# A change to a kernel

A Trainium2 kernel in raw Bass. Each change is traced through the code before it is run; then its result is given, and at the end why.

## The inputs

From the reference program:

~~~python
D_MODEL = 1024
BATCH = 1
SEQ = 256
DEPTH = 2
GRID_W = 64
CTX_LEN = 256
EPS = 1e-6
ROPE_THETA = 10000.0
Q_BLOCK = 128
D_MIX = D_MODEL
DA_HEADS = 4
DA_QK = 32
DA_V = 2 * DA_QK
DA_WIDTH = DA_HEADS * DA_V
DA_IN = 2 * DA_HEADS * 2 * DA_QK + DA_HEADS * DA_V
SSD_HEADS = 8
SSD_P = 64
SSD_INNER = SSD_HEADS * SSD_P
SSD_GROUPS = 2
SSD_STATE = 64
SSD_CONV = 3
SSD_CHUNK = 128
SSD_CONV_DIM = SSD_INNER + 2 * SSD_GROUPS * SSD_STATE
SSD_IN = SSD_INNER + SSD_CONV_DIM + 2 * SSD_HEADS
MLA_HEADS = 4
MLA_Q_RANK = 256
MLA_KV_RANK = 128
MLA_NOPE = 64
MLA_ROPE = 32
MLA_V = 64
MLA_WIDTH = MLA_HEADS * MLA_V
MLA_IN = MLA_Q_RANK + MLA_KV_RANK + MLA_ROPE
MLA_SCALE = (MLA_NOPE + MLA_ROPE) ** -0.5
IN_WIDTH = DA_IN + SSD_IN + MLA_IN
N_EXPERTS = 16
N_GROUPS = 4
TOP_K = 2
D_EXPERT = 512
kernel_name = 'hybrid_dit_diffattn_ssd_mla_moe'
~~~

The reference program's inputs, by name, type and shape:

~~~text
x: float32 [1, 256, 1024]
c: float32 [1, 1024]
ctx: float32 [1, 256, 1024]
c_ctx: float32 [1024]
norm_mix_g: float32 [2, 1024]
norm_ffn_g: float32 [2, 1024]
w_mod: float32 [2, 1024, 6144]
b_mod: float32 [2, 6144]
w_in: float32 [2, 1024, 2480]
w_out: float32 [2, 1024, 1024]
da_lambda: float32 [2, 4, 32]
da_subln_g: float32 [2, 64]
ssd_conv_w: float32 [2, 3, 768]
ssd_conv_b: float32 [2, 768]
ssd_dt_bias: float32 [2, 2, 8]
ssd_a_log: float32 [2, 2, 8]
ssd_d: float32 [2, 8]
ssd_norm_g: float32 [2, 512]
mla_q_norm_g: float32 [2, 256]
mla_kv_norm_g: float32 [2, 128]
mla_w_uq: float32 [2, 256, 384]
mla_w_ukv: float32 [2, 128, 512]
router_w: float32 [1024, 16]
router_bias: float32 [16]
exp_w_gate: float32 [2, 16, 1024, 512]
exp_w_up: float32 [2, 16, 1024, 512]
exp_w_down: float32 [2, 16, 512, 1024]
final_norm_g: float32 [1024]
~~~

## The kernel

This version passes the check below. Parts that the changes do not touch are left out, as marked.

~~~python
import math
from contextlib import ExitStack
import numpy as np
import concourse.bass as bass
from concourse import mybir
ALU = mybir.AluOpType
ACT = mybir.ActivationFunctionType
F32 = mybir.dt.float32
I32 = mybir.dt.int32
BF16 = mybir.dt.bfloat16
AX = mybir.AxisListType
P = 128
DM = 1024
KT = DM // P
NCTX, NLAT = 256, 256
T = NCTX + NLAT
TT = T // P
DEPTH = 2
GRID_W = 64
EPS = 1e-6
DA_H, DA_QK, DA_V = 4, 32, 64
SSD_H, SSD_P, SSD_N, SSD_INNER = 8, 64, 64, 512
# ... lines 23 to 27 left out
NE, NG, DE = 16, 4, 512
# ... lines 29 to 34 left out
B_DTB, B_ALOG, B_D, B_LAM, B_RB, NB = 0, 16, 32, 40, 168, 184
C_ID, C_MF, C_MB, C_ROT, C_COS, C_SIN, C_MROT, C_MCOS, C_MSIN, C_PE, C_PG, C_IOTA, C_TOK, NCONST = (
# ... lines 37 to 51 left out
def shape_constants():
# ... lines 53 to 63 left out
    rows = NLAT // GRID_W
# ... lines 65 to 88 left out
def state_steps(layer):
    return [(0, 0, 1), (1, 1, 0), (0, 1, 2), (1, 0, 3), (0, 2, 3), (1, 3, 2)]
# ... lines 91 to 96 left out
    for i, first in enumerate(heavy):
# ... lines 98 to 114 left out
def z_after(layer, n):
    tiles = {1: 0, 3: 1, 5: 2} if layer == 0 else {1: 2, 3: 3}
    return tiles.get(n)
# ... lines 118 to 124 left out
def hybrid_dit_kernel(nc, consts, x, c, ctx, c_ctx, norm_mix_g, norm_ffn_g, w_mod, b_mod, w_in, w_out, da_lambda,
# ... lines 126 to 128 left out
    with ExitStack() as stack:
        def sb(name, *shape, dtype=F32):
            return stack.enter_context(nc.sbuf_tensor(name, list(shape), dtype))
        sems = {}
        def S(name, layer=None):
            key = name if layer is None else f"{name}_{layer}"
            if key not in sems:
                sems[key] = stack.enter_context(nc.semaphore(key))
            return sems[key]
        FIRST_T = [0, 2]
        cst = sb("cst", P, NCONST)
        ident = cst[:, C_ID:C_ID + P]
        tri = [cst[:, C_MF:C_MF + P], cst[:, C_MB:C_MB + P]]
# ... lines 142 to 147 left out
        bcast = sb("bcast", P, DEPTH, NB)
# ... lines 149 to 157 left out
        rt = sb("rt", P, 12, TT, NE)
# ... lines 159 to 172 left out
        xbc = take(6 * T).rearrange("p (m t) -> p m t", t=T)
# ... lines 174 to 178 left out
        v_ml = take(TT * 256).rearrange("p (t n) -> p t n", n=256)
        b_tok = take(TT * P).rearrange("p (t n) -> p t n", n=P)
        state = take(2 * TT * 256).rearrange("p (d t n) -> p d t n", d=2, n=256)
        tmp_at = at[0]
        ew = take(2 * 1024).rearrange("p (d h i) -> p d h i", d=2, i=P)
        xdt = take(2 * 512).rearrange("p (d n) -> p d n", d=2)
        gm = take(512).rearrange("p (d g i) -> p d g i", d=2, i=P)
# ... lines 186 to 191 stand in the diff
        probs_t = take(1024, tmp_at + 3072).rearrange("p (b k q) -> p b k q", b=2, q=P)
        stats = take(4 * 64, tmp_at + 4096).rearrange("p (s u m) -> p s u m", s=4, m=2)
        o_sb = take(512, tmp_at + 4352).rearrange("p (k n) -> p k n", n=256)
        o_sq = take(256, tmp_at + 4864)
        latent = take(3 * T, tmp_at).rearrange("p (m t) -> p m t", t=T)
        latent_sq = take(3 * T, tmp_at + 3 * T).rearrange("p (m t) -> p m t", t=T)
        r_lat = take(2 * T, tmp_at + 6 * T).rearrange("p (m t) -> p m t", t=T)
# ... lines 199 to 221 left out
        ps = stack.enter_context(nc.psum_tensor("ps", [P, 8, 512], F32))
# ... lines 223 to 229 left out
        after = [("in", 1, n, 0) for n in ("x", "bcv", "dtm", "qk", "z")] + [("out", 1, n, 0) for n in range(2)]
# ... lines 231 to 249 left out
        def first_column(layer, name, m):
            return P * FIRST_T[layer] if (name, m) in (("xbc", 5), ("lat", 0), ("lat", 1)) else 0
        def squares_of(name):
            return squares if name.endswith("ffn") else u
        NORMS = ["0mix", "0ffn", "1mix", "1ffn", "final"]
        eights = {n: 8 * i for i, n in enumerate(NORMS)}
        squares_base = dict(zip(NORMS, (0, 8, 16, 16 + TT - FIRST_T[0], 24 + TT - FIRST_T[0])))
        ready_base = dict(zip(NORMS, (0, 16, 32, 48, 56)))
# ... lines 258 to 263 stand in the diff
        vec_loads, bcast_loads = [], []
        for row, n, src in ((V_BMOD, 48, b_mod), (V_GMIX, 8, norm_mix_g), (V_GFFN, 8, norm_ffn_g),
                            (V_CONVW, 18, ssd_conv_w.rearrange("l a n -> l (a n)")), (V_CONVB, 6, ssd_conv_b),
                            (V_QG, 2, mla_q_norm_g), (V_KVG, 1, mla_kv_norm_g), (V_SSDG, 4, ssd_norm_g)):
            vec_loads.append((vecrows[row:row + n, :, :], src.rearrange("l (r p) -> r l p", p=P)))
        for a in range(2):
            vec_loads.append((vecrows[V_SUBG:V_SUBG + 1, :, 64 * a:64 * a + 64],
                              da_subln_g.rearrange("l (r p) -> r l p", r=1)))
        vec_loads.append((vecrows[V_FING:V_FING + 8, 0, :], final_norm_g.rearrange("(r p) -> r p", p=P)))
        for l in range(DEPTH):
            for at_b, n, src in ((B_DTB, 16, ssd_dt_bias[l].rearrange("a n -> (a n)")),
                                 (B_ALOG, 16, ssd_a_log[l].rearrange("a n -> (a n)")),
                                 (B_D, 8, ssd_d[l]), (B_LAM, 128, da_lambda[l].rearrange("a n -> (a n)")),
                                 (B_RB, 16, router_bias)):
                bcast_loads.append((bcast[:, l, at_b:at_b + n], src.partition_broadcast(P)))
        cond_rows = modrow[0:2 * KT, 0:P]
        cond_loads = [(cond_rows[KT * i:KT * i + KT, :], src.rearrange("(r p) -> r p", p=P))
                      for i, src in enumerate((c_ctx, c[0]))]
# ... lines 282 to 284 left out
        def _(pe):
# ... lines 286 to 289 left out
            def open_bank(name):
                i = len(entry)
                entry[name] = i
                if i >= 2:
                    pe.wait_ge(evacuated, i - 1)
                return ps[:, i % 2, :]
            def close_bank(last):
                last.then_inc(filled, 1)
            def read_back(name):
                pe.wait_ge(evacuated, entry[name] + 1)
# ... lines 300 to 302 left out
            def modulation(part):
                l, g, kk = part
                group = DEPTH_GROUPS * l + g
                bank = ps[:, MOD_BANK, :]
# ... lines 307 to 323 left out
            def spare(n):
                for k in range(mod_done[0], min(mod_done[0] + n, len(MOD_PARTS))):
                    modulation(MOD_PARTS[k])
                mod_done[0] += n
            mod_done = [0]
            def mean_square(name, ready, src, n, c0):
# ... lines 330 to 334 left out
                close_bank(last)
# ... lines 336 to 360 left out
            def project(l):
                first = FIRST_T[l]
# ... lines 363 to 400 left out
            def latents_up(l):
# ... lines 402 to 404 left out
                for hh in range(DA_H):
                    bank = open_bank(f"qm{l}{hh}")
                    for m in range(2):
                        last = nc.tensor.matmul(bank[0:HD, 0:T - c0], wuq[:, m, HD * hh:HD * hh + HD],
                                                latent[:, m, c0:T], start=(m == 0), stop=(m == 1))
                    close_bank(last)
                for hh in range(DA_H):
                    bank = open_bank(f"km{l}{hh}")
                    close_bank(nc.tensor.matmul(bank[0:NOPE, :], wukv[:, P * hh:P * hh + NOPE], latent[:, 2, :],
                                                start=True, stop=True))
                wv = wukv[:, :].rearrange("p (h n) -> p h n", n=P)[:, :, NOPE:P]
                for i in range(2):
# ... lines 417 to 422 left out
                    close_bank(last)
            def rotate(l):
                for m in range(4):
# ... lines 426 to 429 left out
                    close_bank(nc.tensor.matmul(bank[:, 0:NLAT], cst[:, C_ROT:C_ROT + P], qk[:, m, NCTX:T],
                                                start=True, stop=True))
                for hh in range(DA_H):
                    read_back(f"qm{l}{hh}")
                    bank = open_bank(f"qmrot{l}{hh}")
                    close_bank(nc.tensor.matmul(bank[0:HD, 0:NLAT], cst[0:HD, C_MROT:C_MROT + HD],
                                                qm[0:HD, hh, NCTX:T], start=True, stop=True))
                    spare(1)
                read_back(f"kr{l}")
                bank = open_bank(f"krrot{l}")
                close_bank(nc.tensor.matmul(bank[NOPE:HD, 0:NLAT],
                                            cst[NOPE:HD, C_ROT + NOPE:C_ROT + HD], km[NOPE:HD, 0, NCTX:T],
                                            start=True, stop=True))
                spare(1)
            def scan_start(l):
                pe.wait_ge(S("xbc_ready"), 6 * l + 6)
                for t in range(TT):
                    bank = open_bank(f"xs{l}{t}")
                    for m in range(4):
                        last = tr(bank[:, P * m:P * m + P], xbc[:, m, P * t:P * t + P])
                    close_bank(last)
                bank = open_bank(f"btok{l}")
                for t in range(TT):
                    last = tr(bank[:, P * t:P * t + P], xbc[:, 4, P * t:P * t + P])
                close_bank(last)
                pe.wait_ge(S("da_ready"), l + 1)
                bank = open_bank(f"cum{l}")
                for d in range(2):
                    nc.tensor.matmul(bank[:, 32 * d:32 * d + 32], tri[d], sc[:, 2, 32 * d:32 * d + 32], start=True,
                                     stop=True)
                close_bank(nc.tensor.matmul(bank[:, 64:128], ones[:, :], sc[:, 2, :], start=True, stop=True))
            def scan_states(l):
                read_back(f"btok{l}")
                for n, (d, t, _) in enumerate(state_steps(l)):
                    pe.wait_ge(S("xde_ready", l), n + 1)
                    bank = open_bank(f"state{l}{n}")
                    for g in range(2):
                        last = nc.tensor.matmul(bank[64 * g:64 * g + 64, 0:256], b_tok[:, t, 64 * g:64 * g + 64],
                                                xdt[:, n % 2, 256 * g:256 * g + 256], start=True, stop=True)
                    close_bank(last)
# ... lines 470 to 483 stand in the diff
                        if n >= 1:
# ... lines 485 to 511 stand in the diff
                bank = open_bank(f"yT{l}{t}")
                for m in range(4):
                    last = tr(bank[:, P * m:P * m + P], y_acc[:, P * m:P * m + P])
                close_bank(last)
            def attention(l):
                units = attention_units(l)
                before, groups_before = units0 * l, units0 // DA_H * l
                pe.wait_ge(S("roped"), l + 1)
                for s in range(len(units) - DA_H + LAG_TURN + 1):
                    if s == 1:
                        pe.wait_ge(S("y_banks_read", l), TT - FIRST_T[l])
                    if s == 2:
                        y_transposes(l, TT - 1, TT - FIRST_T[l])
                    if s == 3:
                        pe.wait_ge(evacuated, len(entry))
                    if s < len(units):
                        kind, t, hh, nk = units[s]
# ... lines 529 to 531 left out
                        if kind == "da":
                            r0 = 64 * (hh % 2)
                            for m in range(2):
                                r = slice(r0 + 32 * m, r0 + 32 * m + 32)
                                last = nc.tensor.matmul(ps[:, pair + m, 0:nk], qk[r, hh // 2, P * t:P * t + P],
                                                        qk[r, 2 + hh // 2, 0:nk], start=True, stop=True)
                        else:
                            last = nc.tensor.matmul(ps[:, pair, 0:nk], qm[0:HD, hh, P * t:P * t + P],
                                                    km[0:HD, hh, 0:nk], start=True, stop=True)
                        last.then_inc(S("scores_done"), 1)
                    n = s - 2
                    if 0 <= n < len(units):
                        kind, t, hh, nk = units[n]
# ... lines 545 to 550 left out
                        for k in range(nk // P):
                            last = tr(ps[:, 6 + n % 2, P * k:P * k + P], probs[:, n % 3, 0, P * k:P * k + P])
                        last.then_inc(S("probs_turned"), 1)
                    n = s - 3
                    if 0 <= n < len(units):
                        kind, t, hh, nk = units[n]
                        g = n // DA_H
                        if hh == 0 and g >= 2:
# ... lines 559 to 561 left out
                        for k in range(nk // P):
                            last = nc.tensor.matmul(ps[:, g % 2, 64 * hh:64 * hh + 64], probs_t[:, n % 2, k, :],
                                                    v[:, k, 64 * hh:64 * hh + 64], start=(k == 0),
# ... lines 565 to 567 left out
                    if g is not None:
                        pe.wait_ge(S("o_ready"), groups_before + g + 1)
                        for m in range(2):
                            last = tr(ps[:, g % 2, 256 + P * m:256 + P * m + P],
                                      o_sb[:, units[DA_H * g][0] == "ml", P * m:P * m + P])
                        last.then_inc(S("o_turned"), 1)
            def out_projection(l):
                c0 = P * FIRST_T[l]
                pe.wait_ge(S("o_placed"), (units0 * l + len(attention_units(l))) // DA_H)
                for n in range(2):
                    w = wait_chunk(("out", l, n, 0)).rearrange("p (k n) -> p k n", n=512)
                    for m in range(4):
# ... lines 580 to 584 left out
                        close_bank(last)
# ... lines 586 to 608 left out
            def places(l):
                tiles = range(FIRST_T[l], TT)
# ... lines 611 to 752 left out
        def _(dve):
# ... lines 754 to 757 left out
            def claim(name):
                assert read.n == entry[name], (name, read.n, entry[name])
                dve.wait_ge(filled, read.n + 1)
                return ps[:, read.n % 2, :]
# ... lines 762 to 766 left out
            tt, ts, stt = v.tensor_tensor, v.tensor_scalar, v.scalar_tensor_tensor
            def modulation(part):
                l, g, kk = part
                group = DEPTH_GROUPS * l + g
                if kk == 3:
                    dve.wait_ge(S("mod_chunk_used"), 4 * group + 4)
                    v.tensor_copy(modrow[:, :], ps[:, MOD_BANK, :]).then_inc(S("modrow_ready"), 1)
# ... lines 774 to 776 left out
                tt(mod[:, l, 16 * g:16 * g + 16, :].rearrange("p (j s) c -> p j s c", s=4),
                   ps[:, MOD_BANK, :].rearrange("p (s j r) -> p j s r", s=4, j=4)[:, :, :, 0:2],
                   vec[:, l, 16 * g:16 * g + 16].rearrange("p (j s) -> p j s", s=4).unsqueeze(3)
                   .to_broadcast([P, 4, 4, 2]), ALU.add).then_inc(S("mod_placed"), 1)
# ... lines 781 to 787 left out
            def spare(n):
                for k in range(mod_done[0], min(mod_done[0] + n, len(MOD_PARTS))):
                    modulation(MOD_PARTS[k])
                mod_done[0] += n
# ... lines 792 to 812 left out
            def project(l):
                first = FIRST_T[l]
# ... lines 815 to 857 left out
            def latents_up(l):
# ... lines 859 to 861 left out
                for hh in range(DA_H):
                    emptied(v.tensor_copy(km[0:NOPE, hh, :], claim(f"km{l}{hh}")[0:NOPE, :]))
                for i in range(2):
                    emptied(v.tensor_copy(v_ml[:, 2 * i:2 * i + 2, :],
                                          claim(f"vm{l}{i}").rearrange("p (t n) -> p t n", n=256)))
# ... lines 867 to 871 left out
            def rotate(l):
                cos, sin = cst[:, C_COS:C_COS + NLAT], cst[:, C_SIN:C_SIN + NLAT]
                for m in range(4):
                    if m == 2 and l == 0:
                        take_z(l, TT - 1)
                    rope(qk[:, m, NCTX:T], claim(f"qkrot{l}{m}"), cos, sin, slice(0, P))
                for hh in range(DA_H):
                    rope(qm[0:HD, hh, NCTX:T], claim(f"qmrot{l}{hh}"), cst[:, C_MCOS:C_MCOS + NLAT],
                         cst[:, C_MSIN:C_MSIN + NLAT], slice(0, HD))
                    spare(1)
                rope(km[NOPE:HD, 0, NCTX:T], claim(f"krrot{l}"), cos, sin, slice(NOPE, HD))
                spare(1)
                v.tensor_copy(km[NOPE:HD, 1:4, :], km[NOPE:HD, 0:1, :].to_broadcast([ROPE, 3, T])).then_inc(
                    S("roped"), 1)
            def steps_start(l):
                stt(sc[:, 1, :], sc[:, 0, :], -1.0, sc[:, 0, :], ALU.mult, ALU.max).then_inc(S("dt_abs"), 1)
            def steps_one(l):
                dve.wait_ge(S("dt_exp"), 2 * l + 1)
                ts(sc[:, 3, :], sc[:, 2, :], 1.0, None, ALU.add).then_inc(S("dt_u"), 1)
            def steps_end(l):
                dve.wait_ge(S("dt_u"), l + 1)
                link(ts(sc[:, 4, :], sc[:, 3, :], 1.0, None, ALU.is_equal))
                link(stt(sc[:, 5, :], sc[:, 3, :], -1.0, sc[:, 4, :], ALU.add, ALU.add))
                link(v.reciprocal(sc[:, 5, :], sc[:, 5, :]))
                dve.wait_ge(S("dt_exp"), 2 * l + 2)
                link(tt(sc[:, 5, :], sc[:, 5, :], sc[:, 6, :], ALU.mult))
                link(tt(sc[:, 5, :], sc[:, 5, :], sc[:, 4, :], ALU.add))
                link(tt(sc[:, 5, :], sc[:, 5, :], sc[:, 2, :], ALU.mult))
                link(stt(sc[:, 1, :], sc[:, 0, :], 0.0, sc[:, 5, :], ALU.max, ALU.add))
                link(stt(sc[:, 2, 0:32].rearrange("p (t h) -> p t h", t=TT),
                         sc[:, 1, 0:32].rearrange("p (t h) -> p t h", t=TT), -1.0,
                         sc[:, 7, 0:8].unsqueeze(1).to_broadcast([P, TT, SSD_H]), ALU.mult, ALU.mult))
                stt(sc[:, 2, 32:64].rearrange("p (t h) -> p t h", t=TT),
                    sc[:, 1, 32:64].rearrange("p (t h) -> p t h", t=TT), -1.0,
                    sc[:, 7, 8:16].unsqueeze(1).to_broadcast([P, TT, SSD_H]), ALU.mult,
                    ALU.mult).then_inc(S("da_ready"), 1)
            def scan_start(l):
                for t in range(TT):
                    emptied(v.tensor_copy(xbc[:, 0:4, P * t:P * t + P],
                                          claim(f"xs{l}{t}").rearrange("p (m n) -> p m n", n=P)))
                emptied(v.tensor_copy(b_tok, claim(f"btok{l}").rearrange("p (t n) -> p t n", n=P)))
                bank = claim(f"cum{l}")
                emptied(v.tensor_copy(sc[:, 8:10, :], bank[:, 0:128].rearrange("p (a n) -> p a n", n=64)))
                own_read()
                tt(sc[:, 10, :], sc[:, 9, :], sc[:, 8, :], ALU.subtract).then_inc(S("cum_ready"), 1)
            def scan_states(l):
                dve.wait_ge(S("decays_ready"), l + 1)
                tt(sc[:, 5, :], sc[:, 5, :], sc[:, 1, :], ALU.mult).then_inc(S("to_end_ready"), 1)
                first_of = {0: 0, 1: 1}
                for d in range(2):
                    v.memset(state[:, d, first_of[d], :], 0.0).then_inc(S("state_zeroed", l), 1)
                dve.wait_ge(S("state_zeroed", l), 2)
                for n, (d, t, nxt) in enumerate(state_steps(l)):
                    bank = claim(f"state{l}{n}")
                    for g in range(2):
                        r = slice(64 * g, 64 * g + 64)
                        dec = sc[r, 4, 32 * d + 8 * t + 4 * g:32 * d + 8 * t + 4 * g + 4]
                        last = tt(state[r, d, nxt, :].rearrange("p (h n) -> p h n", n=64),
                                  state[r, d, t, :].rearrange("p (h n) -> p h n", n=64),
                                  dec.unsqueeze(2).to_broadcast([64, 4, 64]), ALU.mult)
                    link(last)
                    emptied(tt(state[:, d, nxt, :], state[:, d, nxt, :], bank[:, 0:256], ALU.add))
                    own_read()
                    if z_after(l, n) is not None:
# ... lines 936 to 964 stand in the diff
                                  ps[:, 5:7, 256 * d:256 * d + 256].rearrange("p g (h n) -> p g h n", h=4),
                                  sc[:, 3, 32 * d + 8 * t:32 * d + 8 * t + 8].rearrange("p (g h) -> p g h", g=2)
                                  .unsqueeze(3).to_broadcast([P, 2, 4, SSD_P]), ALU.mult)
                    link(last)
# ... lines 969 to 978 stand in the diff
                dve.wait_ge(S("y_gated", l), i + 1)
                dve.wait_ge(S("y_squared", l), i + 1)
                ts(y_acc, y_acc, small[:, 0:1], None, ALU.mult).then_inc(S("y_normed", l), 1)
            def y_turned(l, t):
                bank = claim(f"yT{l}{t}")
                for m in range(4):
                    last = ts(u[:, 2 + m, P * t:P * t + P], bank[:, P * m:P * m + P],
                              vec[:, l, V_SSDG + m:V_SSDG + m + 1], None, ALU.mult)
                emptied(last)
            def lam(l):
                lv = bcast[:, l, B_LAM:B_LAM + 128].rearrange("p (a b n) -> p a b n", a=2, b=2)
# ... lines 990 to 993 left out
                link(tt(small[:, 8:9], small[:, 7:8], small[:, 6:7], ALU.subtract))
                link(ts(small[:, 8:9], small[:, 8:9], lam_init(l), None, ALU.subtract))
            def attention(l):
# ... lines 997 to 999 left out
                for s in range(len(units) - DA_H + LAG_PLACE + 1):
                    if s == 2:
                        y_turned(l, TT - 1)
                    if s < len(units):
                        kind, t, hh, nk = units[s]
# ... lines 1005 to 1007 left out
                        link(v.tensor_reduce(mx[:, s, 0:nm], ps[:, pair:pair + nm, 0:nk], AX.X, ALU.max))
                        ts(nb[:, s, 0:nm], mx[:, s, 0:nm], -(DA_SCALE if kind == "da" else MLA_SCALE), None,
                           ALU.mult).then_inc(S("max_ready"), 1)
                    n = s - 1
                    if 0 <= n < len(units):
                        kind, t, hh, nk = units[n]
                        dve.wait_ge(S("exp_done"), units0 * l + n + 1)
                        if kind == "da":
                            link(v.reciprocal(rr[:, n, :], rs[:, n, :]))
                            link(tt(rr[:, n, 1:2], rr[:, n, 1:2], small[:, 8:9], ALU.mult))
                            link(ts(probs[:, n % 3, 1, 0:nk], probs[:, n % 3, 1, 0:nk], rr[:, n, 1:2], None, ALU.mult))
# ... lines 1019 to 1022 left out
                    for lag, part in ((LAG_OUT, take_out), (LAG_NORM, norm_out), (LAG_PLACE, place_out)):
                        g = head_part(s, lag)
                        if g is not None and DA_H * g < len(units):
                            part(l, g)
            def take_out(l, g):
                kind = attention_units(l)[DA_H * g][0]
                dve.wait_ge(S("heads_done"), units0 * l + DA_H * (g + 1))
                bank = ps[:, g % 2, 0:256].rearrange("p (h n) -> p h n", n=DA_V)
                ob = o_sb[:, int(kind == "ml"), :].rearrange("p (h n) -> p h n", n=DA_V)
                if kind == "ml":
                    tt(ob, bank, stats[:, 3, DA_H * g:DA_H * g + 4, 0:1].to_broadcast([P, DA_H, DA_V]),
# ... lines 1034 to 1039 left out
            def norm_out(l, g):
                kind, t, _, _ = attention_units(l)[DA_H * g]
                if kind == "da":
                    ob = o_sb[:, 0, :].rearrange("p (h n) -> p h n", n=DA_V)
                    dve.wait_ge(S("o_rstd"), units0 // 8 * l + t - FIRST_T[l] + 1)
                    tt(ob, ob, small[:, 12:16].unsqueeze(2).to_broadcast([P, DA_H, DA_V]),
                       ALU.mult).then_inc(S("o_ready"), 1)
            def place_out(l, g):
                kind, t, _, _ = attention_units(l)[DA_H * g]
                dve.wait_ge(S("o_turned"), units0 // DA_H * l + g + 1)
                bank = ps[:, g % 2, 256:512].rearrange("p (m n) -> p m n", n=P)
# ... lines 1051 to 1067 left out
            def add_experts(l, norm_name):
                tiles = range(FIRST_T[l], TT)
# ... lines 1070 to 1096 left out
            def router(l):
# ... lines 1098 to 1161 left out
                ts(slot_ids[:, f:TT, :], slot_sum[:, f:TT, :], -1.0, None, ALU.add).then_inc(S("slots_ready"), 1)
# ... lines 1163 to 1180 left out
            def experts(l):
# ... lines 1182 to 1187 left out
                with dve.Fori(0, n_more + 1) as p:
# ... lines 1189 to 1193 left out
                    def take_y(b):
                        dve.wait_ge(S("down_done", l), p * nb + (nb + b + 1))
                        dve.wait_ge(S(f"y_stored{b % 2}", l), p * (16 * nb) + 32 * (b // 2 + 1))
                        v.tensor_copy(y_sb[:, b % 2, :], ps[:, 6 + b % 2, :]).then_inc(S("y_ready", l), 1)
# ... lines 1198 to 1253 left out
            for t in (2, 3):
                for half in range(2):
                    emptied(v.tensor_copy(tok[:, t, 512 * half:512 * half + 512], claim(f"out{t}{half}")))
        @block.scalar
        def _(act):
# ... lines 1259 to 1262 left out
            def wait_evac(name):
                act.wait_ge(evacuated, entry[name] + 1)
            def exp_and_ln():
                nc.scalar.preload_act_table_set("natural_log_exp_and_others")
            def rsqrt(dst, src, sem, scale=1.0, bias=0.0):
                link(a(dst, src, ACT.Ln, scale=scale, bias=bias))
                a(dst, dst, ACT.Exp, scale=-0.5).then_inc(sem, 1)
# ... lines 1270 to 1293 left out
            def project(l):
                for m in range(6):
                    act.wait_ge(filled, entry[f"xbc{l}{m}"] + 1)
                    c0 = first_column(l, "xbc", m)
                    a(xbc[:, m, c0:T], ps[:, entry[f"xbc{l}{m}"] % 2, 0:T - c0], ACT.Identity,
                      scale=vec[:, l, V_CONVW + 6 + m:V_CONVW + 7 + m],
                      bias=vec[:, l, V_CONVB + m:V_CONVB + m + 1]).then_inc(S("conv_mid"), 1)
                for m in range(6):
                    wait_evac(f"xbc{l}{m}")
                    c0 = first_column(l, "xbc", m)
                    a(xbc[:, m, c0:T], xbc[:, m, c0:T], ACT.Silu).then_inc(S("xbc_ready"), 1)
# ... lines 1305 to 1315 left out
            def steps(l):
                act.wait_ge(S("dt_abs"), l + 1)
                a(sc[:, 2, :], sc[:, 1, :], ACT.Exp, scale=-1.0).then_inc(S("dt_exp"), 1)
                link(a(sc[:, 7, 0:16], bcast[:, l, B_ALOG:B_ALOG + 16], ACT.Exp))
                act.wait_ge(S("dt_u"), l + 1)
                a(sc[:, 6, :], sc[:, 3, :], ACT.Ln).then_inc(S("dt_exp"), 1)
            def scan(l):
                act.wait_ge(S("cum_ready"), l + 1)
                a(sc[:, 3, :], sc[:, 8, :], ACT.Exp)
                a(sc[:, 4, :], sc[:, 9, :], ACT.Exp)
                a(sc[:, 5, :], sc[:, 10, :], ACT.Exp).then_inc(S("decays_ready"), 1)
# ... lines 1327 to 1336 stand in the diff
            def attention(l):
                units = attention_units(l)
                mx, nb, rs, rr = (stats[:, s] for s in range(4))
                act.wait_ge(S("lam_sums"), l + 1)
                a(small[:, 6:8], small[:, 4:6], ACT.Exp).then_inc(S("lam_exp"), 1)
                for s in range(len(units) - DA_H + LAG_OUT + 1):
                    if s < len(units):
                        kind, t, hh, nk = units[s]
# ... lines 1345 to 1348 left out
                        for m in range(nm):
                            last = a(probs[:, s % 3, m, 0:nk], ps[:, 2 + 2 * (s % 2) + m, 0:nk], ACT.Exp,
# ... lines 1351 to 1354 left out
                    if 0 <= n < len(units):
# ... lines 1356 to 1359 left out
                        nc.scalar.copy(probs_t[:, n % 2, 0:nk // P, :],
                                       ps[:, 6 + n % 2, 0:nk].rearrange("p (k q) -> p k q", q=P)).then_inc(
# ... lines 1362 to 1367 left out
            def experts(l):
                f = FIRST_T[l]
                wait_evac(f"logits{l}")
                lg, aff = rt[:, 0, f:TT, :], rt[:, 1, f:TT, :]
                a(aff, lg, ACT.Exp, scale=-1.0).then_inc(S("logits_exp"), 1)
                for t in range(f, TT):
                    for half in range(2):
                        act.wait_ge(S("ut_turned"), ut_count(l, t, half) + 1)
                        nc.scalar.copy(u_tok[:, t, :].rearrange("p (k q) -> p k q", q=P)[:, :, 64 * half:64 * half + 64],
                                       ps[:, 2 + half, :].rearrange("p (q k) -> p k q", k=KT)).then_inc(
# ... lines 1378 to 1385 left out
                with act.Fori(0, n_more + 1) as p:
# ... lines 1387 to 1395 left out
                    def copy_x(b):
                        act.wait_ge(S("x_turned", l), p * nb + (X_BUFFERS + b + 1))
                        act.wait_ge(S("gu_done", l), p * nb + (nb + b - 1))
                        nc.scalar.copy(x_t[:, b % 2, :, :], ps[:, 4, :].rearrange("p (j s) -> p j s", s=P)).then_inc(
                            S("x_t_ready", l), 1)
                    def silu(b):
                        act.wait_ge(S("gu_done", l), p * nb + (nb + b + 1))
                        a(silu_g, ps[:, 2 + b % 2, 0:256], ACT.Silu).then_inc(S("silu_done", l), 1)
                    def copy_hidden(b):
                        act.wait_ge(S("hid_turned", l), p * nb + (b + 1))
                        nc.scalar.copy(hid_t, ps[:, 5, 0:256].rearrange("p (j s) -> p j s", s=P)).then_inc(
# ... lines 1407 to 1445 left out
            act.wait_ge(filled, entry["conds"] + 1)
            a(small[:, 32:48], ps[:, entry["conds"] % 2, 0:2 * KT], ACT.Exp, scale=-1.0).then_inc(S("cond_exp"), 1)
# ... lines 1448 to 1466 left out
        def _(pool):
            g = nc.gpsimd
            def hb(ap):
                return ap.unsqueeze(2).to_broadcast([P, SSD_H, SSD_P])
            def xs(t):
                return xbc[:, 0:4, P * t:P * t + P].rearrange("p m (a n) -> p m a n", a=2)
            def xb(ap):
                return ap.rearrange("p (m a) -> p m a", a=2).unsqueeze(3).to_broadcast([P, 4, 2, SSD_P])
            def experts(l):
# ... lines 1476 to 1484 left out
                for t in range(FIRST_T[l], TT):
                    for k, dst in enumerate((y_tok, y_tok2)):
# ... lines 1487 to 1494 left out
            for l in range(DEPTH):
                first = FIRST_T[l]
                pool.wait_ge(S("to_end_ready"), l + 1)
                for n, (d, t, _) in enumerate(state_steps(l)):
                    if n >= 2:
                        pool.wait_ge(filled, entry[f"state{l}{n - 2}"] + 1)
# ... lines 1501 to 1530 stand in the diff
            held = {}
            def chunk_source(key):
                kind, l, n, k = key
                if kind == "mod":
                    return [(2 * 2048, w_mod[l].rearrange("(k p) n -> p k n", p=P)[:, 2 * k:2 * k + 2,
                                                                                 2048 * n:2048 * n + 2048], 0, 2048)]
# ... lines 1537 to 1550 left out
            def experts(l):
# ... lines 1552 to 1556 left out
                with sp.Fori(0, passes_left) as p:
                    def free_place(o):
                        return blocks_through(l, o - PAIRS) + nb if o >= PAIRS else blocks_through(l, last_of_pair(o))
                    def load_gate_up(o, e):
                        sp.wait_ge(S("gu_done", l), p * nb + free_place(o))
                        for i, w in enumerate((gate, up)):
# ... lines 1563 to 1583 left out
                    for o, r in list(enumerate(rank_order(l)))[FIXED:]:
# ... lines 1585 to 1603 left out
            for k in range(ZERO_DMAS):
                n = ROWS * DM // (P * ZERO_DMAS * 256)
                sp.dma_start(slots.rearrange("(z p r) n -> z p (r n)", z=ZERO_DMAS, p=P)[k].rearrange(
                    "p (r n) -> p r n", n=256), zeros[:, :].unsqueeze(1).to_broadcast([P, n, 256])).then_inc(
# ... lines 1608 to 1612 left out
            for t in (2, 3):
                for half in range(2):
                    sp.wait_ge(evacuated, entry[f"out{t}{half}"] + 1)
# ... lines 1616 to 1636 left out
~~~

## The check

Each version is built for the chip and then run in the instruction-level simulator with its race detector on. The run must end, and the outputs must be finite and agree with the reference within bounds. A version can fail by a data race, a semaphore race, a deadlock, NaN or inf, wrong values, a read of memory that it has not written, or a refusal by the build. The simulator fills memory that was never written with NaN and refuses most reads of bytes that still belong to an earlier tile.

## Change 1, to the kernel above

~~~diff
--- before.py
+++ after.py
@@ -186,6 +186,12 @@
         y_acc = take(512)
         y_two = take(512)
         y_skip = take(512)
+        ews = [[ew[:, d] for d in range(2)],
+               [u[:, k:k + 2, :].rearrange("p k t -> p (k t)").rearrange("p (h i) -> p h i", i=P) for k in (0, 6)]]
+        gms = [gm, rt[:, 0:8, :, :].rearrange("p s t e -> p (s t e)").rearrange("p (d g i) -> p d g i", d=2, i=P)]
+        b_tok_row = b_tok.rearrange("p t n -> p (t n)")
+        def xdt_of(i, d):
+            return b_tok_row if d == 0 and i % 2 else xdt[:, d, :]
         sc = take(64 * 12).rearrange("p (k n) -> p k n", n=64)
         assert at[0] <= 21760, at[0]
         probs = take(3072, tmp_at).rearrange("p (b m k) -> p b m k", b=3, m=2)
@@ -258,6 +264,8 @@
         units0 = len(attention_units(0))
         def ut_count(layer, t, half):
             return 2 * (TT * layer + t - FIRST_T[layer]) + half
+        def tiles_before(layer):
+            return (TT - FIRST_T[0]) * layer
         entry = {}
         released = {}
         filled, evacuated = S("bank_filled"), S("bank_evacuated")
@@ -470,14 +478,15 @@
                     if z_after(l, n) is not None:
                         project_z(l, z_after(l, n))
             def scan_tiles(l):
-                first = FIRST_T[l]
-                for i, t in enumerate(range(first, TT)):
+                tiles = range(FIRST_T[l], TT)
+                def scores(i):
+                    t = tiles[i]
                     for g in range(2):
                         bank = open_bank(f"cb{l}{t}{g}")
                         r = slice(64 * g, 64 * g + 64)
-                        last = nc.tensor.matmul(bank[:, 0:P], xbc[r, 4, P * t:P * t + P],
-                                                xbc[r, 5, P * t:P * t + P], start=True, stop=True)
-                        close_bank(last)
+                        close_bank(nc.tensor.matmul(bank[:, 0:P], xbc[r, 4, P * t:P * t + P],
+                                                    xbc[r, 5, P * t:P * t + P], start=True, stop=True))
+                def cast_rows(i):
                     for d in range(2):
                         n = 2 * i + d
                         pe.wait_ge(S("rows_built", l), n + 1)
@@ -485,27 +494,35 @@
                             pe.wait_ge(S("decay_clamped", l), n)
                         for b in range(2):
                             last = nc.tensor.matmul(ps[:, 2 + b, :], ones[:, :],
-                                                    ew[:, d, 4 * b:4 * b + 4, :].rearrange("p h i -> p (h i)"),
+                                                    ews[i % 2][d][:, 4 * b:4 * b + 4, :].rearrange("p h i -> p (h i)"),
                                                     start=True, stop=True)
                         last.then_inc(S("rows_cast", l), 1)
                         spare(2)
+                scores(0)
+                cast_rows(0)
+                for i, t in enumerate(tiles):
+                    if i + 1 < len(tiles):
+                        cast_rows(i + 1)
+                    if i:
+                        y_transposes(l, t - 1, i)
+                    if i + 1 < len(tiles):
+                        scores(i + 1)
                     if i == 0:
                         pe.wait_ge(S("states_done"), l + 1)
                     else:
                         pe.wait_ge(S("y_banks_read", l), i)
                     for d in range(2):
+                        pe.wait_ge(S("xdt_ready"), 2 * tiles_before(l) + 2 * i + d + 1)
                         pe.wait_ge(S("w_ready", l), 2 * i + d + 1)
                         for hh in range(SSD_H):
-                            last = nc.tensor.matmul(ps[:, 4, 64 * hh:64 * hh + 64], ew[:, d, hh, :],
-                                                    xdt[:, d, 64 * hh:64 * hh + 64], start=(d == 0 and hh == 0),
+                            last = nc.tensor.matmul(ps[:, 4, 64 * hh:64 * hh + 64], ews[i % 2][d][:, hh, :],
+                                                    xdt_of(i, d)[:, 64 * hh:64 * hh + 64], start=(d == 0 and hh == 0),
                                                     stop=(d == 1 and hh == 7), skip_group_check=True)
                         for g in range(2):
                             r = slice(64 * g, 64 * g + 64)
                             last = nc.tensor.matmul(ps[:, 5 + g, 256 * d:256 * d + 256], xbc[r, 5, P * t:P * t + P],
                                                     state[r, d, t, :], start=True, stop=True)
                     last.then_inc(S("y_summed", l), 1)
-                    if i > 0:
-                        y_transposes(l, t - 1, i)
                     spare(1)
             def y_transposes(l, t, count):
                 pe.wait_ge(S("y_normed", l), count)
@@ -936,29 +953,38 @@
                         take_z(l, z_after(l, n))
                 dve.sem_inc(S("states_done"), 1)
             def scan_tiles(l):
-                first = FIRST_T[l]
-                for i, t in enumerate(range(first, TT)):
-                    if i:
-                        dve.wait_ge(S("w_ready", l), 2 * i)
+                tiles = range(FIRST_T[l], TT)
+                def masked_scores(i):
+                    if i >= 2:
+                        dve.wait_ge(S("w_ready", l), 2 * (i - 1))
                     for g in range(2):
-                        bank = claim(f"cb{l}{t}{g}")
+                        bank = claim(f"cb{l}{tiles[i]}{g}")
                         for d in range(2):
-                            last = tt(gm[:, d, g, :], bank[:, 0:P], tri[d], ALU.mult)
+                            last = tt(gms[i % 2][:, d, g, :], bank[:, 0:P], tri[d], ALU.mult)
                         emptied(last)
+                def clamp(i, d):
+                    dve.wait_ge(S("rows_cast", l), 2 * i + d + 1)
+                    for hh in range(SSD_H):
+                        last = ts(ews[i % 2][d][:, hh, :], ps[:, 2 + hh // 4, P * (hh % 4):P * (hh % 4) + P],
+                                  sc[:, 8, 32 * d + 8 * tiles[i] + hh:32 * d + 8 * tiles[i] + hh + 1], 0.0,
+                                  ALU.subtract, ALU.min)
+                    last.then_inc(S("decay_clamped", l), 1)
+                masked_scores(0)
+                for d in range(2):
+                    clamp(0, d)
+                    spare(2)
+                for i, t in enumerate(tiles):
                     for d in range(2):
-                        n = 2 * i + d
-                        dve.wait_ge(S("rows_cast", l), n + 1)
-                        for hh in range(SSD_H):
-                            last = ts(ew[:, d, hh, :], ps[:, 2 + hh // 4, P * (hh % 4):P * (hh % 4) + P],
-                                      sc[:, 8, 32 * d + 8 * t + hh:32 * d + 8 * t + hh + 1], 0.0, ALU.subtract,
-                                      ALU.min)
-                        last.then_inc(S("decay_clamped", l), 1)
+                        if i + 1 < len(tiles):
+                            clamp(i + 1, d)
                         if i and d == 0:
                             y_norm(l, t - 1)
-                        spare(2)
+                        if i + 1 < len(tiles):
+                            spare(2)
                     if i:
                         y_turned(l, t - 1)
-                    spare(1)
+                    if i + 1 < len(tiles):
+                        masked_scores(i + 1)
                     dve.wait_ge(S("y_summed", l), i + 1)
                     for d, dst in ((1, y_two), (0, y_acc)):
                         last = tt(dst.rearrange("p (g h n) -> p g h n", g=2, h=4),
@@ -969,10 +995,11 @@
                     link(tt(y_acc, y_acc, y_two, ALU.add))
                     tt(y_acc, y_acc, ps[:, 4, :], ALU.add).then_inc(S("y_banks_read", l), 1)
                     dve.wait_ge(S("y_banks_read", l), i + 1)
-                    dve.wait_ge(S("skip_ready", l), i + 1)
+                    dve.wait_ge(S("skip_ready"), tiles_before(l) + i + 1)
                     link(tt(y_acc, y_acc, y_skip, ALU.add))
                     dve.wait_ge(S("z_ready"), l + 1)
                     tt(y_acc, y_acc, z[:, t, :], ALU.mult).then_inc(S("y_gated", l), 1)
+                    spare(1)
                 y_norm(l, TT - 1)
             def y_norm(l, t):
                 i = t - FIRST_T[l]
@@ -1327,10 +1354,14 @@
                 wait_evac(f"z{l}{TT - 1}")
                 a(z[:, FIRST_T[l]:TT, :], z[:, FIRST_T[l]:TT, :], ACT.Silu).then_inc(S("z_ready"), 1)
                 exp_and_ln()
-                for i in range(TT - FIRST_T[l]):
+                def decays(i):
                     for d in range(2):
                         act.wait_ge(S("decay_clamped", l), 2 * i + d + 1)
-                        a(ew[:, d, :, :], ew[:, d, :, :], ACT.Exp).then_inc(S("decay_exp", l), 1)
+                        a(ews[i % 2][d], ews[i % 2][d], ACT.Exp).then_inc(S("decay_exp", l), 1)
+                decays(0)
+                for i in range(TT - FIRST_T[l]):
+                    if i + 1 < TT - FIRST_T[l]:
+                        decays(i + 1)
                     act.wait_ge(S("y_gated", l), i + 1)
                     link(a(y_two, y_acc, ACT.Square, accum_out=small[:, 1:2]))
                     rsqrt(small[:, 0:1], small[:, 1:2], S("y_squared", l), 1.0 / SSD_INNER, small[:, 20:21])
@@ -1501,30 +1532,46 @@
                     g.tensor_tensor(xdt[:, n % 2, :].rearrange("p (m a n) -> p m a n", m=4, a=2), xs(t),
                                     xb(sc[:, 5, 32 * d + 8 * t:32 * d + 8 * t + 8]), ALU.mult).then_inc(
                         S("xde_ready", l), 1)
-                for i, t in enumerate(range(first, TT)):
+                tiles = range(first, TT)
+                def rows(i):
                     for d in range(2):
-                        if i:
-                            pool.wait_ge(S("y_summed", l), i)
-                        g.tensor_tensor(ew[:, d, :, :], tri[d].unsqueeze(1).to_broadcast([P, SSD_H, P]),
-                                        sc[:, 2, 32 * d + 8 * t:32 * d + 8 * t + 8].unsqueeze(2).to_broadcast(
-                                            [P, SSD_H, P]), ALU.mult).then_inc(S("rows_built", l), 1)
-                    for d in range(2):
-                        if i == 0:
-                            pool.wait_ge(filled, entry[f"state{l}{len(state_steps(l)) - 1}"] + 1)
-                        last = g.tensor_tensor(xdt[:, d, :].rearrange("p (m a n) -> p m a n", m=4, a=2), xs(t),
-                                               xb(sc[:, 1, 32 * d + 8 * t:32 * d + 8 * t + 8]), ALU.mult)
-                    if i:
-                        pool.wait_ge(S("y_gated", l), i)
-                    g.tensor_tensor(y_skip.rearrange("p (m a n) -> p m a n", m=4, a=2), xs(t),
-                                    xb(bcast[:, l, B_D:B_D + 8]), ALU.mult).then_inc(S("skip_ready", l), 1)
-                    pool.wait_ge(evacuated, entry[f"cb{l}{t}1"] + 1)
+                        at_dt = 32 * d + 8 * tiles[i]
+                        g.tensor_tensor(ews[i % 2][d], tri[d].unsqueeze(1).to_broadcast([P, SSD_H, P]),
+                                        sc[:, 2, at_dt:at_dt + 8].unsqueeze(2).to_broadcast([P, SSD_H, P]),
+                                        ALU.mult).then_inc(S("rows_built", l), 1)
+                def x_dt(i, d):
+                    at_dt = 32 * d + 8 * tiles[i]
+                    g.tensor_tensor(xdt_of(i, d).rearrange("p (m a n) -> p m a n", m=4, a=2), xs(tiles[i]),
+                                    xb(sc[:, 1, at_dt:at_dt + 8]), ALU.mult).then_inc(S("xdt_ready"), 1)
+                def skip(i):
+                    g.tensor_tensor(y_skip.rearrange("p (m a n) -> p m a n", m=4, a=2), xs(tiles[i]),
+                                    xb(bcast[:, l, B_D:B_D + 8]), ALU.mult).then_inc(S("skip_ready"), 1)
+                def weights(i):
+                    pool.wait_ge(evacuated, entry[f"cb{l}{tiles[i]}1"] + 1)
                     for d in range(2):
                         pool.wait_ge(S("decay_exp", l), 2 * i + d + 1)
                         for gg in range(2):
-                            part = ew[:, d, 4 * gg:4 * gg + 4, :]
-                            last = g.tensor_tensor(part, part, gm[:, d, gg, :].unsqueeze(1).to_broadcast([P, 4, P]),
-                                                   ALU.mult)
+                            part = ews[i % 2][d][:, 4 * gg:4 * gg + 4, :]
+                            last = g.tensor_tensor(part, part, gms[i % 2][:, d, gg, :].unsqueeze(1).to_broadcast(
+                                [P, 4, P]), ALU.mult)
                         last.then_inc(S("w_ready", l), 1)
+                rows(0)
+                pool.wait_ge(filled, entry[f"state{l}{len(state_steps(l)) - 1}"] + 1)
+                x_dt(0, 0)
+                x_dt(0, 1)
+                skip(0)
+                rows(1)
+                weights(0)
+                x_dt(1, 0)
+                for i in range(1, len(tiles)):
+                    weights(i)
+                    pool.wait_ge(S("y_summed", l), i)
+                    x_dt(i, 1)
+                    if i + 1 < len(tiles):
+                        rows(i + 1)
+                        x_dt(i + 1, 0)
+                    pool.wait_ge(S("y_gated", l), i)
+                    skip(i)
                 experts(l)
         @block.sync
         def _(sp):
~~~

### Trace

1. Diff in order.
   - Allocation: `ews` pairs `ew` with views of `u[:, 0:2, :]` and `u[:, 6:8, :]`. `gms` pairs `gm` with `rt[:, 0:8]`. `xdt_of` uses `b_tok` for odd i, d=0.
   - Helper: `tiles_before`.
   - PE `scan_tiles`: `scores` and `cast_rows` run one tile ahead. `y_transposes` moves, and an `xdt_ready` wait is added.
   - DVE `scan_tiles`: `masked_scores` and `clamp` run one tile ahead. `spare` calls move, and `skip_ready` becomes one semaphore for both layers.
   - ACT: `decays` runs one tile ahead on `ews`.
   - Pool: `rows`, `x_dt`, `skip`, `weights` are reordered, and `rows(1)` comes before any `y_summed` wait.

2. Shapes. `u[:, k:k + 2, :]` is 2×512 = 1024 columns, viewed as h=8, i=128, which fits `ew[:, d]`. `rt` is 12×4×16, and its first 8 rows give 8×64 = 512 = 2×2×128, as `gm`. `b_tok` is 4×128 = 512, as `xdt[:, d]`. All are SBUF, so Pool may touch them. No new tensor is allocated, so space does not grow.

3. Does the new bank order agree between PE and DVE? Layer 0, PE: cb0 (two banks), cb1, yT0, cb2, yT1, cb3, yT2, with yT3 in attention. DVE claims cb0 in `masked_scores(0)`, cb1 in trip 0, then in trip 1 `y_turned` 0 and cb2, in trip 2 yT1 and cb3, in trip 3 yT2. The orders match. Spares on PE: 2, 2 for `cast_rows(0)`, 2, 2 for `cast_rows(1)`, then 1. DVE has 2, 2 before the loop, 2, 2 in trip 0, and 1 after `y_gated`. In the last trip both leave only the 1. The counts agree.

4. Can the pipeline lock up? Trip 0: PE `cast_rows(1)` needs `rows(1)`. Pool issues that after `skip(0)`, with only a `filled` wait before it. DVE `clamp(1, d)` follows `rows_cast`. PE's y matmuls need `w_ready` 1 and 2 from `weights(0)`, which needs `decay_exp` from `decays(0)` and the cb0 evacuation. `y_summed` then becomes 1. In trip 1 PE needs `rows(2)`: Pool runs `weights(1)` (needing `decays(1)`, which ACT issues before its `y_gated` wait, and cb1 evacuated in DVE trip 0), waits `y_summed` ≥ 1, runs `x_dt(1, 1)`, then `rows(2)`. `skip(1)` follows `y_gated` ≥ 1. ACT reaches `decays(2)` before its wait for `y_gated` 1 is repeated for tile 1. No instruction in this chain needs a later one; the loop closes at i=3 with no rows(4). Layer 1 has two tiles, and the `rows(2)` branch is off.

5. Buffer reuse. `rows(2)` rewrites `ews[0]`, last read by tile 0's y matmuls; `y_summed` ≥ 1 is incremented by the last matmul of tile 0, and the Trainium skill states that matmuls complete in program order. `x_dt(i, 1)` rewrites `xdt[:, 1]` after `y_summed` ≥ i. `x_dt(2, 0)` rewrites `xdt[:, 0]` after `y_summed` ≥ 1. `masked_scores(2)` rewrites `gms[0]` after `w_ready` ≥ 2, and `masked_scores(3)` rewrites `gms[1]` after `w_ready` ≥ 4. Each reuse has its count.

6. `b_tok` as `xdt_of(1, 0)`: its last readers are the state matmuls. Pool waits `filled` for state 5 before any `x_dt`, and PE order covers states 0 to 4. Ordered.

7. Semaphores. `xdt_ready` and `skip_ready` now cross layers: layer 1 waits start from `tiles_before(1)` = 4, so `xdt_ready` 8+1 and `skip_ready` 4+1. Layer 0 makes 8 and 4 increments. Only Pool increments them. Counts agree.

8. `gms[1]` over `rt`: the router computes logits and affinities into `rt` later in the layer, after this scan. Layer 0 has no earlier router; the first writer under the new name is DVE `masked_scores(1)`, both d and g before `weights(1)` reads. Layer 1 writes on DVE, after the layer 0 experts; the printed lines raise no conflict, though the remaining `rt` readers are left out.

9. `ews[1]` over `u`: who still reads `u` when `rows(1)` writes? `y_turned` writes `u[:, 2 + m]`, m = 0..3, so planes 2 to 5 are disjoint from 0, 1, 6, 7. But `u` also serves as the normed input of the mixer: `squares_of` places mix squares in it, and the z projections take the same input. The body of `project_z` is left out; its input has to be the modulated stream, and `u` is the printed candidate.

10. When does the last z projection of `scan_states` run in layer 0? `z_after` gives `{1: 0, 3: 1, 5: 2}`. In PE `scan_states`, trip n=5 issues the two state matmuls, `close_bank(last)` (which increments `filled`), and only then `project_z(l, z_after(l, n))` for tile 2. So the `filled` count `entry["state05"] + 1` is reached before tile 2's z matmuls start.

11. What holds Pool back? Its lines are `rows(0)`, `pool.wait_ge(filled, entry[f"state{l}{len(state_steps(l)) - 1}"] + 1)`, `x_dt(0, 0)`, `x_dt(0, 1)`, `skip(0)`, `rows(1)`. The three instructions between have no wait. `rows(1)` with d=0 writes all 512 columns of `u[:, 0:2, :]`, and with d=1 `u[:, 6:8, :]`. The z projection of tile 2 contracts over all 8 planes, columns 256 to 383. Nothing on Pool waits for z02 to be filled or evacuated.

12. Might another chain order it transitively? State 5 needs `xde_ready` 6 and evacuations of earlier banks, all before z02. `states_done` is DVE to PE and Pool never waits on it before `rows(1)`; its first wait reached through DVE's later work is in `weights(0)`, which comes after `rows(1)`. So PE reads and Pool writes of `u` are unordered. The removed Pool code wrote `ew`, not `u`, before `y_summed`, so the hazard is new. The three Pool operations of 512 elements take a few microseconds, and eight matmuls with 512 columns may also wait for a bank, so a real overlap is plausible too.

13. Layer 1: `z_after` `{1: 2, 3: 3}` puts both z projections before states 4 and 5, so the state 5 wait covers them. The fault is in layer 0 only.

14. Weighing: pipeline counts, banks and spares close. A remaining fault is Pool's `rows(1)` on `u` against `project_z(0, 2)`, with no ordering path on any schedule; a detector should report it ahead of any wrong value. The uncertainty is the unprinted body of `project_z`. The forecast is a data race.

Verdict before the run: it fails with a data race (chance of passing: 22 in 100).

### Result

The version failed with a data race.

~~~text
RaceCondition: Single-core race (core 0)
READ(u) without proper synchronization with prior op WRITE(u) which is Pool instruction #30, but this READ is only synchronized with Pool instructions through #24.
Prior Instruction I-8604 :  PL TensorTensor out=[dt.float32@u_set:[[4096, 128], [1, 1024]]] in=[dt.float32@cst_set+128:[[1816, 128], [0, 8], [1, 128]], dt.float32@arena_set+21128:[[21760, 128], [1, 8], [0, 128]]] op=AluOpType.mult  update:S[rows_built_0]++1
Current Instruction I-454 :  PE Matmult wait:S[bank_evacuated]>=53 out=[dt.float32@ps_set:[[4096, 128], [1, 512]]] in=[dt.float32@ring_set:[[16384, 128], [1, 512]], dt.float32@u_set+256:[[4096, 128], [1, 128]]] start_tensor_calc=True stop_tensor_calc=False tile_size=(128, 128) tile_position=(0, 0) 
~~~

## Trying a fix

Steps 9 to 12 found this. The message's Pool write of u, 1024 columns from 0 with rows_built_0, is rows(1), d=0; the PE Matmult reading u+256 over 128 columns fits plane 0 of tile 2. Pool must wait for a bank filled after that projection.

~~~diff
--- before.py
+++ after.py
@@ -1561,4 +1561,5 @@
                 x_dt(0, 1)
                 skip(0)
+                pool.wait_ge(filled, entry[f"cb{l}{tiles[0]}0"] + 1)
                 rows(1)
                 weights(0)
~~~

PE fills the first cb bank after every z projection of scan_states, so the count covers their reads of u. scores(0) precedes cast_rows(1) and needs no product of rows(1); no cycle arises. No semaphore total or space changes. The remaining risk is a second race hidden by this one, chiefly at the other borrowed buffer, rt, in layer 1, where several readers are left out. Chance of passing: 82 in 100.

The patched version passed the check.

The patch cures the fault in the simulator; it was not run on a chip. PE opens `cb{l}{tiles[0]}0` behind every projection of `scan_states`, so its fill count covers their reads. The patch also holds `rows(1)` behind the cb bank in layer 1, where step 13 found no fault. The printed code shows no other place to mend.

## Why change 1 failed

A `filled` count covers the PE work up to the matmul that increments it, and nothing issued behind it. That rule follows from the code and the message. Before the change the scan's Pool code wrote only `ew`, `xdt` and `y_skip`, so the short count was harmless to `u`. The Trainium skill's architecture overview calls unsynchronised access to the same memory a real hazard, so a chip could compute z from overwritten `u`; not run.

The trace in hindsight. The forecast of a data race was right, and by the right cause. Steps 10 to 12 decided it.

Step 4 is wrong in one place: "before its wait for `y_gated` 1 is repeated for tile 1". ACT waits for `y_gated` ≥ 1 in trip 0, before `decays(2)`; tile 1's wait is for ≥ 2. The lockup finding stands.

Step 9 rested on the left-out body of `project_z`; the message's read of `u` bears it out. Step 8 left the other `rt` readers open. The patched version keeps `gms` over `rt` and passed, which settles that for the simulator only. It also keeps the pipeline of steps 3 to 7.

To carry over. When a buffer becomes scratch for work pulled earlier, list its last readers in issue order and check that the writer is ordered after all of them, by its own wait or through others; here the count for state 5 stops two projections short.
